# Value range of the register-held waits on the output-DMA semaphores at the kernel tail

A Trainium2 kernel in Tile, reviewed for correctness before it was run.

## The reference

~~~python
import numpy as np
def setup_inputs():
    n_experts, capacity, hidden, expert_hidden = 8, 256, 512, 2048
    return {
        "x": np.random.randn(n_experts, capacity, hidden).astype(np.float32),
        "w1": np.random.randn(n_experts, hidden, expert_hidden).astype(np.float32),
        "w2": np.random.randn(n_experts, expert_hidden, hidden).astype(np.float32),
        "b1": np.random.randn(n_experts, expert_hidden).astype(np.float32),
        "b2": np.random.randn(n_experts, hidden).astype(np.float32),
    }
def reference(x: np.ndarray, w1: np.ndarray, w2: np.ndarray,
              b1: np.ndarray, b2: np.ndarray) -> np.ndarray:
    h = np.matmul(x, w1) + b1[:, np.newaxis, :]
    h = np.maximum(h, 0)
    return (np.matmul(h, w2) + b2[:, np.newaxis, :]).astype(np.float32)
import numpy as _np_drawn
_drawn = setup_inputs
def setup_inputs():
    _np_drawn.random.seed(5911908)
    return _drawn()
~~~

## The kernel before

This version deadlocked:

~~~text
DeadlockException: Deadlock detected!
  line 387, in kernel: with _tile.TileContext(nc) as tc:
~~~

~~~python
from contextlib import ExitStack
import concourse.bass as bass
import concourse.tile as tile
from concourse import bass_utils, mybir
from concourse._compat import with_exitstack
@with_exitstack
def kernel_body(
    ctx: ExitStack,
    tc: tile.TileContext,
    x: bass.AP,
    w1: bass.AP,
    w2: bass.AP,
    b1: bass.AP,
    b2: bass.AP,
    out: bass.AP,
):
    nc = tc.nc
    fp32 = mybir.dt.float32
    fp16 = mybir.dt.float16
    relu_of = mybir.ActivationFunctionType.Relu
    E, T, H = x.shape
    M = w1.shape[2]
    P = 128
    nTB = T // P
    nKC = H // P
    nJ = M // P
    B = 32
    nB = P // B
    LAG = 3
    NW = 3
    NX = 4
    NH = LAG + 1
    NPH = 4
    GROUPS = {0: 4, 4: 2}
    GROUP_OF = {f + i: (f, n) for f, n in GROUPS.items() for i in range(n)}
    FIRST = {0: 1, 1: 1, 2: 2, 4: 4}
    X_OF = {f + i: (f, n, i) for f, n in FIRST.items() for i in range(n)}
    HALVED = (E - 2, E - 1)
    CUT = nJ // 2
    def sb(name, shape, dt=fp16):
        return nc.alloc_sbuf_tensor(name, shape, dt).ap()
    w1_f = sb("w1sb", [P, NW * nKC * M + nJ])
    w1_sb = w1_f[:, 0 : NW * nKC * M].rearrange("p (n kc m) -> p n kc m", n=NW, kc=nKC)
    w2_sb = sb("w2sb", [P, NW, nJ, H])
    hT = sb("hTsb", [P, NH, nJ, T])
    xT = sb("xTsb", [P, NX, nKC, T])
    x16 = {f: sb(f"x16_{f}", [P, n * nTB, H]) for f, n in FIRST.items()}
    grouped = {f: sb(f"outg{f}", [P, n * nTB, H], fp32) for f, n in GROUPS.items()}
    pair = [sb(f"pair{i}", [P, nTB, H], fp32) for i in range(2)]
    b2_sb = sb("b2sb", [1, E * H])
    b1_rows = sb("b1rows", [E * nB, M // nB], fp32)
    b1T = sb("b1T", [P, nJ * B + nB - 1], fp32)
    ident = sb("ident", [P, P])
    ones1 = sb("ones1", [1, P])
    steps = hT[:, NH - 1, 0 : B * B // T, :].rearrange("p a (n c) -> p (a n) c", c=B)
    steps_turned = hT[:, NH - 1, B * B // T : 2 * B * B // T, :].rearrange(
        "p a (n c) -> p (a n) c", c=B)
    ph = [nc.alloc_psum_tensor(f"ph{i}", [P, 512], fp32).ap() for i in range(NPH)]
    po = nc.alloc_psum_tensor("po", [P, 2, nTB, 512], fp32).ap()
    def sem(name):
        return nc.alloc_semaphore(name)
    s_xg = {f: sem(f"s_xg{f}") for f in FIRST if f >= 2}
    s_w1 = [sem(f"s_w1_{e}") for e in range(E)]
    s_w2 = {(e, h): sem(f"s_w2_{e}_{h}") for e in range(E) for h in range(2 if e in HALVED else 1)}
    s_b1 = sem("s_b1")
    s_b2 = sem("s_b2")
    s_out = {e: sem(f"s_out{e}") for e in (0, 4, E - 2)}
    memsets = sem("memsets")
    turned_steps = sem("turned_steps")
    made_ident = sem("made_ident")
    cast = sem("cast")
    pt_full = sem("pt_full")
    xT_full = sem("xT_full")
    b1T_full = sem("b1T_full")
    w1_in = sem("w1_in")
    w2_in = sem("w2_in")
    ph_full = sem("ph_full")
    ph_free = sem("ph_free")
    po_full = sem("po_full")
    po_free_a = sem("po_free_a")
    po_free_d = sem("po_free_d")
    def rows_of(e):
        return P // GROUP_OF[e][1] if e in GROUP_OF else P
    def x_rows(e):
        return FIRST[X_OF[e][0]] * nTB
    def relu(e, j):
        rows = rows_of(e)
        R = x_rows(e)
        to, columns = hT[:, e % NH, j, :], ph[j % NPH][:, 0:T]
        if T // rows > R:
            m = T // rows // R
            to = to.rearrange("p (m r i) -> p m r i", m=m, r=R)
            columns = columns.rearrange("p (r i m) -> p m r i", r=R, m=m)
        else:
            m = R // (T // rows)
            to = to.rearrange("p (r i m) -> p r i m", m=m, i=rows // m)
            columns = columns.rearrange("p (m r i) -> p r i m", m=m, i=rows // m)
        at = j * B + e * nB + nB - 1
        return nc.scalar.activation(
            out=to, in_=columns, func=relu_of, bias=b1T[:, at : at + 1], scale=1.0)
    def result(e):
        if e in GROUP_OF:
            first, n = GROUP_OF[e]
            return grouped[first], (e - first) * (P // n), P // n, n
        return pair[e - (E - 2)], 0, P, 1
    def evict(e, tb, k, copy):
        t, at, rows, split = result(e)
        return copy(
            out=t[at : at + rows, tb * split + k, :],
            in_=po[k * rows : (k + 1) * rows, e % 2, tb, 0:H])
    def pieces(e, tb, on_scalar):
        split = result(e)[3]
        lo = min(2, split) if e == 0 and tb == 0 else (split if tb else 0)
        return range(0, lo) if on_scalar else range(lo, split)
    def out_of(first, n):
        return out[first : first + n].rearrange("e (p r) h -> (e p) r h", r=n * nTB)
    def run_sync():
        s = nc.sync
        for step in range(E + LAG):
            if step < E:
                s.wait_ge(s_w1[step], 16)
                s.sem_inc(w1_in, 1)
            if step >= LAG:
                e = step - LAG
                for h in range(2):
                    if (e, h) in s_w2:
                        s.wait_ge(s_w2[e, h], 16)
                    s.sem_inc(w2_in, 1)
                    if e == E - 1 and h == 0:
                        s.wait_ge(po_free_a, E)
                        s.wait_ge(po_free_d, E)
                        s.dma_start(out=out_of(E - 2, 1), in_=pair[0]).then_inc(s_out[E - 2], 16)
    def run_gpsimd():
        g = nc.gpsimd
        def load_w1(e):
            if e >= NW:
                g.wait_ge(ph_full, nJ * (e - NW + 1))
            g.dma_start(
                out=w1_sb[:, e % NW], in_=w1[e].rearrange("(p kc) m -> p kc m", kc=nKC)
            ).then_inc(s_w1[e], 16)
        def load_w2(e):
            if e >= NW:
                g.wait_ge(po_full, 4 * (e - NW + 1))
            src = w2[e].rearrange("(p j) h -> p j h", j=nJ)
            cuts = (0, CUT, nJ) if e in HALVED else (0, nJ)
            for h, (lo, hi) in enumerate(zip(cuts, cuts[1:])):
                g.dma_start(
                    out=w2_sb[:, e % NW, lo:hi], in_=src[:, lo:hi]).then_inc(s_w2[e, h], 16)
        def load_x(first):
            n = FIRST[first]
            g.dma_start(
                out=x16[first],
                in_=x[first : first + n].rearrange("e (p r) h -> (e p) r h", r=n * nTB),
            ).then_inc(s_xg[first], 16)
        load_w1(0)
        g.dma_start(
            out=b2_sb, in_=b2.rearrange("e h -> (e h)").rearrange("(o f) -> o f", o=1)
        ).then_inc(s_b2, 16)
        g.dma_start(
            out=b1_rows, in_=b1.rearrange("e (b i) -> (e b) i", b=nB)).then_inc(s_b1, 16)
        g.memset(steps, 0.0).then_inc(memsets, 1)
        g.memset(ident, 0.0).then_inc(memsets, 1)
        g.memset(ones1, 1.0).then_inc(memsets, 1)
        g.wait_ge(memsets, 1)
        g.memset(steps.rearrange("p n c -> p (n c)")[:, :: B + 1], 1.0).then_inc(memsets, 1)
        for step in range(1, E + LAG):
            if step < E:
                if step in FIRST and step >= 2:
                    load_x(step)
                load_w1(step)
            if step == 1:
                tc.wait_critical_data_deps()
            if step >= LAG:
                load_w2(step - LAG)
        g.wait_ge(s_w2[E - 1, 0], 16)
        for first in sorted(GROUPS, reverse=True):
            done = 1 + first + GROUPS[first]
            g.wait_ge(po_free_a, done)
            g.wait_ge(po_free_d, done)
            g.dma_start(out=out_of(first, GROUPS[first]), in_=grouped[first]).then_inc(
                s_out[first], 16)
    def run_scalar():
        a = nc.scalar
        a.sem_inc(ph_free, NPH)
        a.sem_inc(po_free_a, 1)
        a.wait_ge(turned_steps, 1)
        a.wait_ge(memsets, 4)
        for b in range(nB):
            part = slice(b * B, (b + 1) * B)
            ins = a.copy(out=ident[part, part], in_=steps_turned[part, :, 0])
        ins.then_inc(made_ident, 1)
        a.wait_ge(b1T_full, 1)
        for step in range(E + LAG):
            if step < E:
                for j in range(nJ):
                    a.wait_ge(ph_full, nJ * step + j + 1)
                    if j == 0 and step >= NH:
                        a.wait_ge(po_full, 4 * (step - NH + 1))
                    relu(step, j).then_inc(ph_free, 1)
            if step >= LAG:
                e = step - LAG
                todo = [(tb, k) for tb in range(nTB) for k in pieces(e, tb, True)]
                for n, (tb, k) in enumerate(todo):
                    a.wait_ge(po_full, 4 * e + 3 + tb)
                    if e == E - 1 or e == E - 2:
                        a.wait_ge(cast, 2)
                    ins = evict(e, tb, k, a.copy)
                ins.then_inc(po_free_a, 1)
    def run_vector():
        v = nc.vector
        v.sem_inc(po_free_d, 1)
        v.wait_ge(memsets, 4)
        v.transpose(out=steps_turned, in_=steps).then_inc(turned_steps, 1)
        for e in range(2):
            v.tensor_copy(out=x16[e], in_=pair[e]).then_inc(cast, 1)
        for e in range(2):
            v.wait_ge(pt_full, e + 1)
            v.tensor_copy(
                out=xT[:, e],
                in_=ph[2 + e].bitcast(fp16).rearrange("p (kc t) -> p kc t", kc=nKC),
            ).then_inc(xT_full, 1)
        v.wait_ge(s_b1, 16)
        for b in range(nB):
            ins = v.transpose(
                out=b1T[b * B : (b + 1) * B, nB - 1 - b : nB - 1 - b + nJ * B],
                in_=b1_rows.rearrange("r (i j) -> r j i", j=nJ))
        ins.then_inc(b1T_full, 1)
        def turn(e):
            first, n, at = X_OF[e]
            R, wide = n * nTB, P // n
            if at == 0:
                v.wait_ge(s_xg[first], 16)
            if e >= NX:
                v.wait_ge(ph_full, nJ * (e - NX + 1))
            to = xT[:, e % NX].rearrange("p kc (r i) -> p kc r i", r=R)
            for half in range(wide // B):
                p0 = at * wide + half * B
                for b in range(nB):
                    src = x16[first][p0 : p0 + B, :, b * (H // nB) : (b + 1) * (H // nB)]
                    ins = v.transpose(
                        out=to[b * B : (b + 1) * B, :, :, half * B : (half + 1) * B],
                        in_=src.rearrange("p r (i kc) -> p kc r i", kc=nKC))
            ins.then_inc(xT_full, 1)
        turn(2)
        turn(3)
        for e in range(E):
            if e + NX < E:
                turn(e + NX)
            todo = [(tb, k) for tb in range(nTB) for k in pieces(e, tb, False)]
            for tb, k in todo:
                v.wait_ge(po_full, 4 * e + 3 + tb)
                ins = evict(e, tb, k, v.tensor_copy)
            ins.then_inc(po_free_d, 1)
    def run_tensor():
        t = nc.tensor
        t.wait_ge(made_ident, 1)
        for e in range(2):
            t.wait_ge(cast, e + 1)
            pt = ph[2 + e].bitcast(fp16).rearrange("p (kc r i) -> p kc r i", kc=nKC, r=nTB)
            for r in range(nTB):
                rows = x16[e][:, r, :].rearrange("p (i kc) -> p kc i", kc=nKC)
                for kc in range(nKC):
                    ins = t.transpose(out=pt[:, kc, r, :], in_=rows[:, kc, :], identity=ident)
            ins.then_inc(pt_full, 1)
        t.wait_ge(xT_full, 2)
        t.wait_ge(memsets, 4)
        t.wait_ge(s_b2, 16)
        mult, mod, least = (getattr(mybir.AluOpType, n) for n in ("mult", "python_mod", "min"))
        xT_f = xT.rearrange("p n kc t -> p (n kc t)")
        w2_f = w2_sb.rearrange("p n j h -> p (n j h)")
        hT_f = hT.rearrange("p n j t -> p (n j t)")
        po_f = po.rearrange("p n tb h -> p (n tb h)")
        names = ("due", "w1_at", "x_at", "due2", "w2_at", "h_at", "o_at", "b_at", "next_e", "all_h", "next_s")
        due, w1_at, x_at, due2, w2_at, h_at, o_at, b_at, next_e, all_h, next_s = (
            t.alloc_register(n) for n in names)
        for r in (due, w1_at, x_at, due2, w2_at, h_at, o_at, b_at, next_e, next_s):
            t.reg_mov(r, 0)
        def val(r, top, low=0):
            return t.snap(r, min_val=low, max_val=top)
        def turn_over(r, by, size):
            t.reg_add(r, r, by)
            t.reg_alu(r, r, size, mod)
        t.reg_add(due, due, 2)
        t.reg_add(next_s, next_s, 1)
        with t.Fori(0, E + LAG) as s:
            with t.If(s < E):
                turn = val(next_s, E, 1)
                t.wait_ge(w1_in, turn)
                t.wait_ge(xT_full, turn)
                t.reg_add(next_s, next_s, 1)
                x_e = val(x_at, (NX - 1) * nKC * T)
                with t.Fori(0, 2):
                    w1_j = val(w1_at, (NW - 1) * nKC * M + CUT)
                    for i in range(CUT):
                        if i % 2 == 0:
                            t.wait_ge(ph_free, val(due, E * nJ, 1))
                        for kc in range(nKC):
                            if i % 2 == 1 and kc == nKC - 1:
                                t.reg_add(due, due, 2)
                            ins = t.matmul(
                                out=ph[i % NPH][:, 0:T],
                                lhsT=w1_f[:, bass.ds(w1_j + (kc * M + i), M)].rearrange(
                                    "p (q j) -> p q j", j=nJ)[:, :, 0],
                                rhs=xT_f[:, bass.ds(x_e + kc * T, T)],
                                start=(kc == 0),
                                stop=(kc == nKC - 1),
                            )
                        ins.then_inc(ph_full, 1)
                    t.reg_add(w1_at, w1_at, CUT)
                turn_over(w1_at, nKC * M - nJ, NW * nKC * M)
                turn_over(x_at, nKC * T, NX * nKC * T)
            with t.If(s >= LAG):
                o = val(o_at, nTB * 512)
                b_e = val(b_at, (E - 1) * H)
                for tb in range(nTB):
                    t.matmul(
                        out=po_f[:, bass.ds(o + tb * 512, H)],
                        lhsT=ones1,
                        rhs=b2_sb[0:1, bass.ds(b_e, H)],
                        start=True,
                        stop=False,
                        skip_group_check=True,
                    )
                with t.Fori(0, 2):
                    t.reg_add(due2, due2, 1)
                    t.wait_ge(w2_in, val(due2, 2 * E, 1))
                    w_e = val(w2_at, (NW * nJ - CUT) * H)
                    h_e = val(h_at, (NH * nJ - CUT) * T)
                    for tb in range(nTB):
                        for j in range(CUT):
                            ins = t.matmul(
                                out=po_f[:, bass.ds(o + tb * 512, H)],
                                lhsT=hT_f[:, bass.ds(h_e + (j * T + tb * P), P)],
                                rhs=w2_f[:, bass.ds(w_e + j * H, H)],
                                start=False,
                                stop=(j == CUT - 1),
                                skip_group_check=True,
                            )
                        ins.then_inc(po_full, 1)
                    turn_over(w2_at, CUT * H, NW * nJ * H)
                    turn_over(h_at, CUT * T, NH * nJ * T)
                turn_over(o_at, nTB * 512, 2 * nTB * 512)
                t.reg_add(b_at, b_at, H)
                t.reg_add(next_e, next_e, 1)
                t.reg_alu(all_h, next_e, nJ, mult)
                t.reg_add(all_h, all_h, nJ + NPH)
                t.reg_alu(all_h, all_h, E * nJ + NPH, least)
                done, turned = val(next_e, E, 1), val(all_h, E * nJ + NPH, 1)
                t.wait_ge(po_free_a, done)
                t.wait_ge(po_free_d, done)
                t.wait_ge(ph_free, turned)
    for e in range(2):
        tc.keep_in_program_order(nc.sync.dma_start(
            out=pair[e], in_=x[e].rearrange("(p tb) h -> p tb h", tb=nTB)))
    with tc.tile_critical(sync_engine=mybir.EngineType.Pool, no_gpsimd_drain=True):
        run_gpsimd()
        run_sync()
        run_scalar()
        run_vector()
        run_tensor()
        nc.sync.wait_ge(po_free_a, 1 + E)
        nc.sync.wait_ge(po_free_d, 1 + E)
    tc.keep_in_program_order(nc.sync.dma_start(out=out_of(E - 1, 1), in_=pair[1]))
    landed = nc.sync.alloc_register("landed")
    nc.sync.reg_mov(landed, 16)
    for e in s_out:
        tc.keep_in_program_order(nc.sync.wait_ge(s_out[e], nc.sync.snap(landed, min_val=16, max_val=16)))
_INS = ['x', 'w1', 'w2', 'b1', 'b2']
_OUTS = [((8, 256, 512), 'float32')]
def kernel(**inputs):
    import numpy as _np
    import concourse.bacc as _bacc
    import concourse.tile as _tile
    from concourse import mybir as _mybir
    from concourse.bass_utils import run_bass_kernel_spmd as _run
    nc = _bacc.Bacc("TRN2", target_bir_lowering=False, num_devices=1)
    arrays, args = {}, []
    for name in _INS:
        a = _np.ascontiguousarray(inputs[name])
        if a.dtype.kind in "iu":
            a = a.astype(_np.int64)
        arrays[f"in_{name}_dram"] = a
        args.append(nc.dram_tensor(f"in_{name}_dram", a.shape, _mybir.dt.from_np(a.dtype), kind="ExternalInput").ap())
    for i, (shape, dtype) in enumerate(_OUTS):
        dt = _mybir.dt.from_np(_np.dtype(dtype))
        args.append(nc.dram_tensor(f"out_{i}_dram", shape, dt, kind="ExternalOutput").ap())
    with _tile.TileContext(nc) as tc:
        kernel_body(tc, *args)
    r = _run(nc, [arrays], core_ids=[0])
    got = tuple(r.results[0][f"out_{i}_dram"] for i in range(len(_OUTS)))
    return got[0]
~~~

## The change

The kernel runs an eight-expert MLP in one critical section with hand-written semaphores, and sends the last expert's output from outside that section. After that DMA is issued, the sync engine waits for the three output DMAs that were started inside. Each wait takes its target from the register `landed`, which holds 16. The change declares the snapped value as lying between 1 and 16 instead of exactly 16, so that the build treats it as a run-time value when it schedules the tail.

~~~diff
--- before.py
+++ after.py
@@ -363,9 +363,9 @@
     tc.keep_in_program_order(nc.sync.dma_start(out=out_of(E - 1, 1), in_=pair[1]))
     landed = nc.sync.alloc_register("landed")
     nc.sync.reg_mov(landed, 16)
     for e in s_out:
-        tc.keep_in_program_order(nc.sync.wait_ge(s_out[e], nc.sync.snap(landed, min_val=16, max_val=16)))
+        tc.keep_in_program_order(nc.sync.wait_ge(s_out[e], nc.sync.snap(landed, min_val=1, max_val=16)))
 _INS = ['x', 'w1', 'w2', 'b1', 'b2']
 _OUTS = [((8, 256, 512), 'float32')]
 def kernel(**inputs):
     import numpy as _np
~~~

## The check

The check is the build for the chip, then a run in the instruction-level simulator with its race detector on. The run must end, and the outputs must be finite and agree with the reference within bounds. The ways it can end:

A. it passes
B. a data race: two accesses to the same memory (SBUF, PSUM or DRAM) that nothing orders, a PSUM bank conflict among them
C. a semaphore race: a wait that different increments can meet, or an increment or clear that is not ordered with a wait and can change what the wait sees
D. deadlock or hang: instructions wait on each other for ever, whether the build finds the cycle, the simulator stops, or the run times out
E. NaN or inf turns up in an output or on the way
F. wrong values: finite, but they differ from the reference by more than the check allows
G. a read of memory that was never written or still holds another tile's data, or an access out of bounds
H. the build refuses the kernel: no space, an operand or instruction that the hardware rules do not allow, or a check of the builder such as low-precision accumulation
I. the chip stops the program with an error

## The review, before the run

**Tail waits (the changed line).** `s_out` has keys 0, 4 and 6. Each semaphore gets exactly one `.then_inc(..., 16)`: two from gpsimd (`out_of(first, GROUPS[first])`) and one from sync (`out_of(E - 2, 1)`). `reg_mov(landed, 16)` is untouched, so the run-time target is still 16. By the Trainium skill's "DMA: Bandwidth & Descriptors", only the full 16 means that all data has landed. No other increment can meet these waits.

The old version failed while the context closed, so the question is what the build makes of the wait. The increments sit inside `tile_critical`, which is scheduled as one unit. A wait outside it with a known target of 16 can look unmeetable to the scheduler. A range of 16 to 16 is a constant in all but name, so folding it would explain the deadlock. A range of 1 to 16 cannot be folded. If the scheduler instead tests the lower bound against a semaphore it believes is 0, then 1 blocks as surely as 16. No shown line settles this, so this is the place that deserves the least trust. Waits with a lower bound of 1 are already used on the tensor engine, as in `val(due, E * nJ, 1)`, so the form itself is legal.

`reg_mov` is not wrapped in `keep_in_program_order`; its order before the waits rests on register dependencies. The waits follow the final DMA, which reads `pair[1]` and so follows the section.

**Real deadlock inside the section.** Sync and tensor consume w1(s), then w2(s-3), in the same order.
- gpsimd blocks on `ph_full >= 16*(e-2)` before w1(e), and on `po_full >= 4*(e-2)` before w2(e). For w1(7) that is 80, reached in tensor step 4. For w2(7) it is 20, reached in step 7, whose loads are already issued.
- Sync waits for `po_free_* >= 8` between the halves of expert 7. The count is 1 plus evictions 0 to 6, and none of those needs the second half of expert 7. No cycle.

**ph banks.** Use n needs `ph_free >= n+1`. `due` is n+2 at each even n and covers two banks; its last used value is 128. Banks 2 and 3 first hold the fp16 transposes, and `t.wait_ge(xT_full, 2)` closes that use.

**po banks.** At the end of expert e, tensor waits for `po_free >= e+1`, which means e-1 has been evicted before its bank pair is rewritten. `po_full` rises four times per expert and evictions wait for 4e+3+tb. For e=0, tb=0, scalar reads partitions 0–63 and vector 64–127: different quadrants.

**hT, xT, w1, w2.** Slot reuse is guarded by `po_full` or `ph_full`. `all_h` is 16(e+2)+4, capped at 132, so the relus of the next expert have finished.

**Accumulation.** The bias matmul has `start=True`, and later matmuls into that bank have `start=False`. Each `tb` has its own bank.

**Layouts.** w1 column q*16+j matches the w2 row p*16+j. The relu permutation for e=0 sends r*128+i*4+m to slot (m*2+r)*32+i, token i*8+2m+r on both sides. For e=4 both sides give i*8+4m+r. In `b1T`, 3-b+32j+4e+b' equals the read column only for b'=b.

**Bounds and space.** The last w1 slice ends at 24591 of 24592. SBUF totals about 201 KB per partition, below the roughly 208 KiB in the skill's "SBUF — State Buffer". PSUM uses 4+4 banks.

**pair.** Scalar waits for `cast >= 2` before overwriting it; vector has waited for `pt_full >= 2`, which tensor raises after its own wait for `cast >= 2`. The sync engine waits for both `po_free` counts to reach 9 before the last DMA. Initial loads rely on the wait at the section's entry, which the change leaves alone.

**Numerics.** The operands are fp16 with fp32 accumulation; h is of order 100 and outputs of order 1000, so no overflow.

Chances: A 62%, B 3%, C 4%, D 23%, E 1%, F 2%, G 2%, H 2%, I 1%.

Forecast: A

## The result

The version deadlocked.

~~~text
DeadlockException: Deadlock detected!
simulate(): machine quiescent with 17 timeline(s) still parked — deadlock:
  core 0 I-159: parked on SemWait { wait: SyncWait { sync_type: semaphore, id: 134, ant_name: Some("ph_full"), wait_mode: sem_ge_imm, wait_value: Some(1), wait_reg: None }, receive_overhead_ns: 8 }
  core 0 I-161: parked on DeviceAcquire { device: Engine { engine: Activation, component: WAIT_STAGE }, role: OTHER, parts: DeviceParts { mask: 65535, mode: 0 } }
  core 0 I-163: parked on DeviceAcquire { device: Engine { engine: Activation, component: WAIT_STAGE }, role: OTHER, parts: DeviceParts { mask: 65535, mode: 0 } }
  core 0 I-165: parked on DeviceAcquire { device: Engine { engine: Activation, component: WAIT_STAGE }, role: OTHER, parts: DeviceParts { mask: 65535, mode: 0 } }
  core 0 I-167: parked on DeviceAcquire { device: Engine { engine: Activation, component: WAIT_STAGE }, role: OTHER, parts: DeviceParts { mask: 65535, mode: 0 } }
  core 0 I-169: parked on DeviceAcquire { device: Engine { engine: Activation, component: WAIT_STAGE }, role: OTHER, parts: DeviceParts { mask: 65535, mode: 0 } }
  core 0 I-171: parked on DeviceAcquire { device: Engine { engine: Activation, component: WAIT_STAGE }, role: OTHER, parts: DeviceParts { mask: 65535, mode: 0 } }
  core 0 I-173: parked on DeviceAcquire { device: Engine { engine: Activation, component: WAIT_STAGE }, role: OTHER, parts: DeviceParts { mask: 65535, mode: 0 } }
  core 0 I-175: parked on DeviceAcquire { device: Engine { engine: Activation, component: WAIT_STAGE }, role: OTHER, parts: DeviceParts { mask: 65535, mode: 0 } }
  core 0 I-183: parked on DeviceAcquire { device: Engine { engine: Activation, component: ISSUE_QUEUE }, role: OTHER, parts: DeviceParts { mask: 65535, mode: 0 } }
  core 0 I-500: parked on SemWait { wait: SyncWait { sync_type: semaphore, id: 101, ant_name: Some("s_xg4"), wait_mode: sem_ge_imm, wait_value: Some(16), wait_reg: None }, receive_overhead_ns: 11 }
  core 0 I-604: parked on SemWait { wait: SyncWait { sync_type: semaphore, id: 132, ant_name: Some("w1_in"), wait_mode: sem_ge_reg, wait_value: None, wait_reg: Some("PE_PE_next_s_snap_601") }, receive_overhead_ns: 12 }
  core 0 I-72: parked on SemWait { wait: SyncWait { sync_type: semaphore, id: 134, ant_name: Some("ph_full"), wait_mode: sem_ge_imm, wait_value: Some(16), wait_reg: None }, receive_overhead_ns: 8 }
  core 0 I-741: parked on SemWait { wait: SyncWait { sync_type: semaphore, id: 122, ant_name: Some("s_out0"), wait_mo
~~~

## The repair

A later version passed the same check. Against the failing version:

~~~diff
--- before.py
+++ after.py
@@ -360,11 +360,13 @@
         run_tensor()
         nc.sync.wait_ge(po_free_a, 1 + E)
         nc.sync.wait_ge(po_free_d, 1 + E)
-    tc.keep_in_program_order(nc.sync.dma_start(out=out_of(E - 1, 1), in_=pair[1]))
-    landed = nc.sync.alloc_register("landed")
-    nc.sync.reg_mov(landed, 16)
-    for e in s_out:
-        tc.keep_in_program_order(nc.sync.wait_ge(s_out[e], nc.sync.snap(landed, min_val=1, max_val=16)))
+    last = tc.keep_in_program_order(nc.sync.dma_start(out=out_of(E - 1, 1), in_=pair[1]))
+    with tc.issue_after(last.ins):
+        landed = nc.sync.alloc_register("landed")
+        nc.sync.reg_mov(landed, 16)
+        whole = nc.sync.snap(landed, min_val=1, max_val=16)
+        for e in s_out:
+            nc.sync.wait_ge(s_out[e], whole)
 _INS = ['x', 'w1', 'w2', 'b1', 'b2']
 _OUTS = [((8, 256, 512), 'float32')]
 def kernel(**inputs):
~~~

## Why

**Code order.** The holder is written first. Inside the critical section, `run_sync` executes `s.wait_ge(s_w1[step], 16)` and then `s.sem_inc(w1_in, 1)`. The waiter is written last, after the section: `nc.sync.wait_ge(s_out[e], ...)`, whose first key is 0. Both run on the sync engine.

**What the message shows.** I-741 is parked on `s_out0`. Only the tail loop waits on that semaphore, so the sync engine is standing in the tail. The section has barely begun. I-159 on Activation waits for `ph_full` to reach 1, which is the relu wait at step 0, j = 0. No first-layer group has therefore finished, so I-604 is the tensor engine's first trip, waiting for `w1_in` to reach 1.

Sync would have raised `w1_in` as soon as the first weight load landed. GpSimd issued that load long before, because it already stands at I-72, `ph_full` >= 16. That is `load_w1(3)`, with nJ * (3 - 3 + 1) = 16. Sync therefore reached the tail wait before its own first increment in the section: the wait was placed ahead of the section on its queue.

**The cycle.**
- Sync waits for `s_out0`, which GpSimd's output DMA of the group at 0 raises at the end of `run_gpsimd`.
- GpSimd waits for `ph_full` >= 16, which the tensor engine raises.
- The tensor engine waits for `w1_in`, which sync raises behind its own wait.

The other shown waiters follow from it. Activation has no `ph_full`. The vector engine (I-500) is in `turn(4)` and waits for `s_xg4`, whose load GpSimd issues at step 4, after the blocked `load_w1(3)`.

**The fault.** A tail wait touches no tile, and its semaphores are raised by hand, so no data dependency ties it to the section. `tc.keep_in_program_order(nc.sync.wait_ge(...))` did not hold it behind the section here. The final DMA does have such a tie, since it reads `pair[1]`, which the section writes. The changed line alters only the declared range of `landed`; it adds no order, and the target stays 16.

**The repair.** `last = tc.keep_in_program_order(...)` keeps the final DMA, and `with tc.issue_after(last.ins):` gives each sync instruction in the block an edge to it. The DMA follows the section through `pair[1]`, so the waits follow it too and GpSimd's output DMAs can be reached. This removes the cycle itself. It does not merely silence the check, because the same three semaphores are still waited for at 16.

The bounds `min_val=1, max_val=16` are the same in the failing and the passing version, so they were not sufficient. Taking one snap, `whole`, in place of three breaks no link of the cycle. The semaphore counts, PSUM banks, layouts and numerics have nothing to do with it.

**Not settled.** What exactly `keep_in_program_order` promises for a wait is not shown. Whether the earlier version deadlocked on the same cycle is not shown either, since its message names no waiter. No run of `issue_after` with bounds 16 to 16 is shown, nor a run of the repair's lines apart from each other. The message is cut off inside the fourteenth of its 17 parked entries.

## On a chip

With this order on the sync queue a chip would hang too: sync would sit on `s_out0` while the increments that lead to it stand behind it in its own stream. This rests on the code and on the Trainium skill's "Debugging Trainium Hangs", which names unsatisfiable semaphore waits as a cause of hangs; no chip run is shown.

## The review in hindsight

The review named the tail as the place that deserved the least trust and gave D 23%, but it looked for the danger in the value of the wait. The step that went wrong is "The waits follow the final DMA, which reads `pair[1]` and so follows the section." Of the two, only the DMA reads `pair[1]`. The review gives no ground for the waits staying behind the DMA; the code offered their written order and the `keep_in_program_order` wrapper, whose promise is not shown.

A second step leaned the same way: "A range of 16 to 16 is a constant in all but name, so folding it would explain the deadlock." No code line or tool message shown supported folding, and it turned a question of placement into one of bounds.

Two things in the code were open to a reader before any run. `nc.sync.wait_ge(s_out[e], ...)` names no tile, so nothing in the data flow holds it behind the section. Sync also owns `s.sem_inc(w1_in, 1)`, so one tail wait placed early starves the tensor engine and then GpSimd, which would raise `s_out0`. The diff changed no ordering line of a version that had already deadlocked.

The check inside the section ("No cycle") is not contradicted: each parked section instruction that the message shows traces back to the missing `w1_in`.

## What to carry to other kernels

When a raw semaphore wait stands outside a critical section, on an engine that also has work inside it, look for the edge that keeps it behind that section. A wait that names no tile gets none from data flow through memory; here an explicit edge to the final DMA, which reads a buffer the section writes, came with the version that passed. Ask what happens if the scheduler places the wait first: if the same engine must later make an increment that leads to it, the result is a deadlock. Changing the declared bounds of a wait target names no instruction that the wait must follow, and here it left the kernel deadlocked.
